# A change to a kernel

A Trainium2 kernel in raw Bass. Each change is traced through the code before it is run; then its result is given, and at the end why.

## The inputs

From the reference program:

~~~python
D_MODEL = 1024
BATCH = 1
SEQ = 1024
DEPTH = 2
DEC_BATCH = 8
DEC_SEQ = 16
PAST_LEN = 128
CHUNK = 64
N_MIXERS = 2
N_A = (DEPTH + 1) // 2
N_B = DEPTH // 2
H_A = 4
DK = D_MODEL // (2 * H_A)
DV = D_MODEL // H_A
QK_W = H_A * DK
V_W = H_A * DV
A_PROJ = 2 * QK_W + 2 * V_W + 2 * H_A
GATE_CAP = 15.0
F_BIAS = 3.0
MLP_CHUNK = 128
G_B = 4
MLP_INNER = 2 * D_MODEL
DG = MLP_INNER // G_B
D_FF = -(-8 * D_MODEL // (3 * 256)) * 256
EPS = 1e-6
kernel_name = 'hybrid_mlstm_chunkmlp_stream_step'
_drawn_inputs = setup_inputs
def setup_inputs(seed: int = 0) -> dict:
    key = jax.random.key(seed)
    ks = jax.random.split(key, 24)
    f32 = jnp.float32
    nrm = lambda k, s, sc: jax.random.normal(k, s, f32) * sc
    a_b_gate = jnp.concatenate([
        nrm(ks[8], (N_A, H_A), 0.1),
        F_BIAS + nrm(ks[9], (N_A, H_A), 0.5)], axis=-1)
    return {
        'x_prompt': nrm(ks[0], (BATCH, SEQ, D_MODEL), 1.0),
        'x_sample': nrm(ks[1], (DEC_BATCH, DEC_SEQ, D_MODEL), 1.0),
        'state_C': nrm(ks[2], (DEC_BATCH, N_A, H_A, DV, DK), 0.1),
        'state_n': nrm(ks[3], (DEC_BATCH, N_A, H_A, DK), 0.5),
        'state_m': nrm(ks[4], (DEC_BATCH, N_A, H_A), 0.5),
        'g_mix': 1.0 + nrm(ks[5], (DEPTH, D_MODEL), 0.02),
        'g_ffn': 1.0 + nrm(ks[6], (DEPTH, D_MODEL), 0.02),
        'g_final': 1.0 + nrm(ks[7], (D_MODEL,), 0.02),
        'a_w_in': nrm(ks[10], (N_A, D_MODEL, A_PROJ), D_MODEL ** -0.5),
        'a_b_gate': a_b_gate,
        'a_g_out': 1.0 + nrm(ks[11], (N_A, V_W), 0.02),
        'a_w_out': nrm(ks[12], (N_A, V_W, D_MODEL), V_W ** -0.5),
        'b_w_in': nrm(ks[13], (N_B, D_MODEL, 2 * MLP_INNER), D_MODEL ** -0.5),
        'b_g_v': 1.0 + nrm(ks[14], (N_B, MLP_INNER), 0.02),
        'b_w_s': nrm(ks[15], (N_B, G_B, MLP_CHUNK, MLP_CHUNK), MLP_CHUNK ** -0.5),
        'b_b_s': 1.0 + nrm(ks[16], (N_B, G_B, MLP_CHUNK), 0.02),
        'b_w_out': nrm(ks[17], (N_B, MLP_INNER, D_MODEL), MLP_INNER ** -0.5),
        'f_w_gu': nrm(ks[18], (DEPTH, D_MODEL, 2 * D_FF), D_MODEL ** -0.5),
        'f_w_down': nrm(ks[19], (DEPTH, D_FF, D_MODEL), D_FF ** -0.5),
    }
def setup_inputs(seed=0):
    import zlib
    import numpy as np
    out = dict(_drawn_inputs(seed))
    spreads = {}
    factors = {'g_ffn': 2.974, 'g_final': 2.865, 'a_g_out': 4.658, 'b_g_v': 2.786, 'b_b_s': 5.418}
    for name, (base, spread) in spreads.items():
        noise = np.random.default_rng([zlib.crc32(name.encode()), seed]).standard_normal(out[name].shape)
        drawn = base * np.exp(spread * noise) if base else spread * noise
        out[name] = __import__('jax').numpy.asarray(drawn.astype(out[name].dtype))
    for name, factor in factors.items():
        out[name] = (out[name] * factor).astype(out[name].dtype)
    return out
~~~

## The kernel

This version passes the check below. Parts that the changes do not touch are left out, as marked.

~~~python
from contextlib import ExitStack
import concourse.bass as bass
import concourse.mybir as mybir
from concourse.alu_op_type import AluOpType as ALU
# ... lines 5 to 10 stand in the diff
SEQ = 1024
DEC_B, DEC_S = 8, 16
NT = (SEQ + DEC_B * DEC_S) // P
NP = SEQ // P
TOK = NT * P
NG = 3
# ... lines 17 to 23 stand in the diff
CAP = 15.0
INNER = 2 * D
NF = INNER // P
G_B = 4
FPG = NF // G_B
D_FF = 2816
EPS = 1e-6
BIG = 1e30
IN_BANK = list(range(8)) + [0, 1, 2, 3] + [4, 6, 7, 3, 1, 2]
GATE_BANKS = [5, 3, 4]
ROW_PARTS = [(5, 384, 8, 1), (6, 0, 0, 3), (6, 384, 6, 1), (7, 0, 3, 3), (7, 384, 7, 1)]
ROWS_READY = [2, 4, 5]
FREE_UNITS = 5
G_OUT, G_MIX, G_FFN, G_FINAL, G_V, G_ALL = 0, KD, 3 * KD, 5 * KD, 6 * KD, 6 * KD + NF
Q_A, Q_M, Q_WI, Q_EMT, Q_WS, Q_DECAY, NQ = 0, 1, 2, 3, 4, 5, 6
class WeightPhase:
    def __init__(self, before, iterations, slots, back):
        self.base = before.end if before else 0
        self.n, self.slots = len(slots), slots
        self.end = self.base + iterations * self.n
        self.back = back
    def count(self, i, u, add=0):
        return i * self.n + (self.base + u + add)
# ... lines 47 to 92 left out
def step(i, each, add):
    return i * each + (add if type(i) is int else each + add)
def prepared(layer, i, pos):
    return step(i, N_POS, POS_LAYER * layer + pos + 1 - (N_POS - N_POS0 if type(i) is not int or i > 0 else 0))
# ... lines 97 to 101 left out
    return step(i, 12, 12 * (N_FFN - 1) * layer - 12 + 6 * kind + 3 * s + n + 1)
def loaded_raw(layer, i, which):
    return step(i, 48, 16 * (3 * N_FFN * layer + which + 1))
P_ORDER = [(g, f) for a in range(2) for g in range(NG) for f in range(KD * a, KD * (a + 1))]
BY_GROUP = [(g, k) for g in range(NG) for k in range(KD)]
U_PIECES = [(u, g) for u in range(4) for g in range(NG)]
U_PIECES_LAST = U_PIECES[:6] + [(2, 0), (2, 1), (3, 0), (3, 1), (2, 2), (3, 2)]
U_FREES = [n for n, (u, g) in enumerate(U_PIECES) if g == 0]
U_FREES_LAST = [0, 3, 6, 11]
SPLITS_AFTER = {8: 4, 9: 4, 10: 4, 11: 36}
def u_pieces(i):
    return (U_PIECES_LAST, U_FREES_LAST) if type(i) is int and i == NF // 4 - 1 else (U_PIECES, U_FREES)
def splits_after(n):
    done = sum(v for k, v in SPLITS_AFTER.items() if k < n)
    return P_ORDER[done:done + SPLITS_AFTER.get(n, 0)]
LAST_K = KD - 1
TURN_WITH = [(2, 3, 4), (3, 4, 6)]
LOWS_WITH = {**{m: m - 1 for m in range(1, 9)}, **{m: m - 3 for m in range(11, 15)}}
SUMS_WITH = {15: 0, 16: 1, 17: 2}
PLAIN_NORMS = [0, 2]
def hi_done(n, g, k):
    return KD * NG * PLAIN_NORMS.index(n) + BY_GROUP.index((g, k)) + 1
# ... lines 124 to 132 stand in the diff
def late_before(m):
    return max(n for n in range(m) if late_bank(n) == late_bank(m))
LN_DVE = [NP, 0, 2, 4, 6]
LN_ACT = [1, 3, 5, 7]
TICKETS = (["s"] * 3 + ["ctr"] * 4 + ["nt"] + ["u"] * NP + ["us"] * 4 + ["un", "cfin"]
           + ["pv"] * NT + ["o"] * 2 + ["ht"] * 4 + ["o"] + ["ht"] * 2)
BY_ACT = {"ctr", "nt", "cfin", "o"}
def ticket(name, k=0):
    return [t for t, x in enumerate(TICKETS) if x == name][k]
def taken(t):
    mine = TICKETS[t] in BY_ACT
    return sum((x in BY_ACT) == mine for x in TICKETS[:t + 1])
NTICK = len(TICKETS)
N_ACT = sum(x in BY_ACT for x in TICKETS)
N_DVE = NTICK - N_ACT
def build(nc, x_prompt, x_sample, state_C, state_n, state_m, g_mix, g_ffn, g_final,
          a_w_in, a_b_gate, a_g_out, a_w_out, b_w_in, b_g_v, b_w_s, b_b_s, b_w_out,
          f_w_gu, f_w_down,
          y_prompt, y_sample, C_prompt, n_prompt, m_prompt, C_sample, n_sample, m_sample, v_rows):
    ctx = ExitStack()
    with ctx:
        def sb(name, shape, dt=F32, stack=ctx):
            return stack.enter_context(nc.sbuf_tensor(name, shape, dt))
        def sem(name):
            return ctx.enter_context(nc.semaphore(name))
        xT = sb("xT", [P, KD, TOK])
        w_raw = [sb(f"w_raw{r}", [P, KD, P]) for r in range(2)]
        ident = sb("ident", [P, P])
# ... lines 161 to 165 left out
        with ExitStack() as part:
            sb("below_weights", [P, STAGE_WORDS], F32, part)
            eps_t = sb("eps_t", [P, 1], F32, part)
            w_hi = [sb(f"w_hi{s}", [P, KD, P], F32R, part) for s in range(3)]
# ... lines 170 to 283 left out
        ps = [ctx.enter_context(nc.psum_tensor(f"ps{b}", [P, 512], F32)) for b in range(8)]
        def bank(b, n=TG):
            return ps[b % 8][:, 0:n]
        ident_ok, const_ok = sem("ident_ok"), sem("const_ok")
        x_loaded = [sem(f"x_loaded{g}") for g in range(NG)]
        rows_loaded = sem("rows_loaded")
# ... lines 290 to 325 left out
        wd_mm, wd_add = sem("wd_mm"), sem("wd_add")
        c_loaded, n_loaded, c_stored = sem("c_loaded"), sem("n_loaded"), sem("c_stored")
        stored = sem("stored")
        g_scaled = [sem(f"g_scaled{x}") for x in range(2)]
        s_scaled = [sem(f"s_scaled{x}") for x in range(2)]
        g_silu = [sem(f"g_silu{x}") for x in range(2)]
        h_full = [sem(f"h_full{x}") for x in range(2)]
        h_his = [sem(f"h_his{x}") for x in range(2)]
        h_los = [sem(f"h_los{x}") for x in range(2)]
        d_mm = [sem(f"d_mm{x}") for x in range(2)]
        d_add = [sem(f"d_add{x}") for x in range(2)]
        bu_scaled = sem("bu_scaled")
        bv_mm, bv_gelu = sem("bv_mm"), sem("bv_gelu")
        b_loaded, b_mixed = sem("b_loaded"), sem("b_mixed")
        bw_tr, bw_copied, mix_ok = sem("bw_tr"), sem("bw_copied"), sem("mix_ok")
        ln_stat, ln_root, ln_scale = sem("ln_stat"), sem("ln_root"), sem("ln_scale")
        ln_dve, ln_act = sem("ln_dve"), sem("ln_act")
        bv_stat = sem("bv_stat")
        mx_mm, mx_act, mx_dve = sem("mx_mm"), sem("mx_act"), sem("mx_dve")
        gv_loaded, row_stored = ([sem(f"{x}{r}") for r in range(2)] for x in ("gv_loaded", "row_stored"))
        gv_done = sem("gv_done")
        bu_mm, bu_gelu, bu_gate, bu_bias = sem("bu_mm"), sem("bu_gelu"), sem("bu_gate"), sem("bu_bias")
# ... lines 348 to 354 stand in the diff
        def tiles(ap):
            return ap.rearrange("p (c t) -> p c t", c=TPG)
        def wide(t):
            return t[:, :, :].rearrange("p (k a) n -> p k (a n)", a=2)
        def quart(t, q):
            return t[..., q * QT:(q + 1) * QT]
        def left(layer, t, pos):
            half = pos % 2
            return t[W_TENSORS[layer][pos % 6 // 2]][:, KH * half:KH * (half + 1), :]
        def raw_half(c, half):
            return w_raw[c][:, KH * half:KH * (half + 1), :]
        def left_source(kind_pos):
            return [raw_half(0, 0), raw_half(0, 0), left_sum[:, :, :], raw_half(1, 0), raw_half(0, 1),
                    left_sum[:, :, :], raw_half(1, 1)][kind_pos]
        def piece_of(t, s, o):
            c, n = C_OF[o]
            return quart(t[:, c, :], 2 * s + n)
        @block.sync
        def _(sp):
            def load(phase, i, u, src, width=P):
                ahead = phase.count(i, u, -1)
                if type(ahead) is not int or ahead > 0:
                    sp.wait_ge(split, ahead)
                r = phase.raw(u)
                dst = w_raw[r][:, :, 0:width]
# ... lines 380 to 383 left out
            for g in range(NG):
# ... lines 385 to 387 left out
                if g == 0:
                    for at, src, n in ((G_MIX, g_mix.rearrange("l (k p) -> (l k) p", p=P), 2 * KD),
# ... lines 390 to 393 left out
                        sp.dma_start(gain_rows[at:at + n, :], src).then_inc(rows_loaded, 16)
# ... lines 395 to 404 left out
            def head(h):
# ... lines 406 to 408 left out
                for u, col in enumerate((h * DK, h * DK + QK_W)):
                    if u > 0 or type(h) is not int:
                        load(W_HEADS, h, u, a_in[:, :, bass.ds(col, P)])
                for u in (2, 3):
                    sp.wait_ge(split, W_HEADS.count(h, u, -1))
# ... lines 414 to 416 left out
                if type(h) is int:
# ... lines 418 to 428 left out
                if type(h) is int:
# ... lines 430 to 487 left out
            for u in range(2 * V_GROUPS):
                sp.wait_ge(split, W_BV.count(0, u, -1))
# ... lines 490 to 512 left out
            def store_rows(q):
                sp.wait_ge(gv_done, q + 1)
                sp.dma_start(v_rows.rearrange("b l s f -> (b l s) f")[:, q * RQ:(q + 1) * RQ], row_buf[q % 2])\
                    .then_inc(row_stored[q % 2], 16)
            load_gain(0)
            load_gain(1)
            for q in range(4):
                store_rows(q)
                if q < 2:
                    load_gain(q + 2)
            sp.wait_ge(row_stored[0], 32)
            sp.dma_start(bias_b[:, :, :], b_b_s.unsqueeze(0).to_broadcast([P, 1, G_B, P])
                         .rearrange("p o g t -> p (o g) t")).then_inc(b_mixed, 16)
            sp.wait_ge(mx_mm, 4 * NT)
            sp.dma_start(rstd_b[:, :], rstd_kept.to_broadcast([P, TOK])).then_inc(b_rstd_back, 16)
            with sp.Fori(1, NF // 4) as i:
                for u in range(4):
                    load_u(i, u)
            b_out = b_w_out[0].rearrange("(a k p) n -> a p k n", a=2, p=P)
            with sp.Fori(0, KD // 2) as i:
                for u in range(4):
                    load(W_BO, i, u, b_out[u % 2][:, :, bass.ds(i * (2 * P) + (u // 2) * P, P)])
# ... lines 535 to 541 stand in the diff
                dst = y_prompt[0, c * P:(c + 1) * P, :] if c < NP else y_sample.rearrange("b s d -> (b s) d")
                sp.dma_start(dst, y_out[:, c, :]).then_inc(stored, 16)
            sp.wait_ge(c_stored, 16 * 5 * H + 1)
            sp.wait_ge(stored, 16 * (2 + NT))
        @block.gpsimd
        def _(pool):
            n = 0
            def link(ins):
                nonlocal n
                n += 1
                ins.then_inc(pool_step, 1)
                pool.wait_ge(pool_step, n)
            link(nc.gpsimd.memset(ident[:, :], 0.0))
            link(nc.gpsimd.affine_select(out=ident[:, :], in_=ident[:, :], compare_op=ALU.not_equal, fill=1.0,
                                         base=0, pattern=[[-1, P]], channel_multiplier=1))
            nc.gpsimd.drain().then_inc(ident_ok, 1)
            nc.gpsimd.memset(eps_t[:, :], EPS)
            link(nc.gpsimd.memset(ones[:, :], 1.0))
            link(nc.gpsimd.affine_select(out=tri[:, :], in_=ones[:, :], compare_op=ALU.is_ge, fill=0.0,
                                         base=0, pattern=[[1, P]], channel_multiplier=-1))
            def by_stream(t):
                return t.rearrange("p (b s) -> p b s", b=DEC_B)
# ... lines 564 to 590 left out
            def split_unit(phase, i, u, slot_free=None):
                r, s = phase.raw(u), phase.slots[u]
                if slot_free is None:
                    pool.wait_ge(used, phase.count(i, u, 1 + FREE_UNITS - phase.back[u]))
# ... lines 595 to 597 left out
                nc.gpsimd.tensor_tensor(w_hi[s][:, :, :], w_raw[r][:, :, :],
                                        ones[:, :].unsqueeze(1).to_broadcast([P, KD, P]), ALU.mult)\
                    .then_inc(hi_split, 1)
                pool.wait_ge(hi_split, phase.count(i, u, 1))
                nc.gpsimd.tensor_tensor(w_lo[s][:, :, :], w_raw[r][:, :, :], w_hi[s][:, :, :].bitcast(F32),
# ... lines 603 to 605 left out
            nc.gpsimd.tensor_tensor(w_hi[s][:, :, 0:2 * H], w_raw[r][:, :, 0:2 * H],
# ... lines 607 to 609 left out
            nc.gpsimd.tensor_tensor(w_lo[s][:, :, 0:2 * H], w_raw[r][:, :, 0:2 * H],
                                    w_hi[s][:, :, 0:2 * H].bitcast(F32), ALU.subtract).then_inc(split, 1)
# ... lines 612 to 616 left out
            def ffn(layer):
                def lower(i, pos, src):
                    pool.wait_ge(left_hi, prepared(layer, i, pos))
                    nc.gpsimd.tensor_tensor(left(layer, w_lo, pos), src, left(layer, w_hi, pos).bitcast(F32),
# ... lines 621 to 666 left out
            split_unit(W_BO, 0, 1, (used, W_BO.count(0, 1, 1 + FREE_UNITS - 3)))
# ... lines 668 to 675 left out
        def _(pe):
            for _ in range(FREE_UNITS - 1):
                pe.drain().then_inc(used, 1)
            def passes(out, slot, blocks, hi, lo, first, last_one, frees=False, ready=None):
                n, total = 0, 3 * len(blocks)
                for k in blocks:
                    if ready is not None:
                        ready(k)
                    for w, x in ((w_hi, hi), (w_hi, lo), (w_lo, hi)):
# ... lines 685 to 690 left out
            def unit_piece(phase, u, g, b, norm=None, frees=None):
                def ready(k):
                    pe.wait_ge(n_lo, lo_done(norm, g, k))
                return passes(bank(b), phase.slots[u], range(KD), lambda k: tok(xn_hi[:, k, :], g),
                              lambda k: tok(xn_lo[:, k, :], g), True, True, g == 0 if frees is None else frees,
                              None if norm is None else ready)
            def spread_all(g, b=7):
                pe.wait_ge(b_diag, 1)
                pe.matmul(bank(b - g), ones[:, :], vs[:, g * TPG:(g + 1) * TPG, NF - 1, :], start=True, stop=True)\
                    .then_inc(r_sum, 1)
            def row_sums():
                for c in range(NT):
                    pe.wait_ge(summed, NG + c // TPG + 1)
                    ins = pe.matmul(ps[4][:, VW + c:VW + c + 1], rstd_b[:, c * P:(c + 1) * P], ones[:, 0:1],
                                    start=True, stop=True)
                ins.then_inc(y_sum, 1)
            def gate_piece(g):
                for k in range(KD):
                    pe.wait_ge(n_lo, lo_done(0, g, k))
                    for m, (w, x) in enumerate(((w_hi, xn_hi), (w_hi, xn_lo), (w_lo, xn_hi))):
                        ins = pe.matmul(bank(GATE_BANKS[g])[0:2 * H, :], w[W_GATES.slots[0]][:, k, 0:2 * H],
                                        tok(x[:, k, :], g), start=(k == 0 and m == 0), stop=(k == KD - 1 and m == 2))
                        if g == 0 and k == 0 and m == 0:
                            ins.then_inc(used, 1)
                ins.then_inc(gt_mm, 1)
            def turned_in(b, t=2 * NT):
                n = in_before(b, t)
                pe.wait_ge(xt_act if n % 2 else xt_dve, n // 2 + 1)
            def first_query(g):
# ... lines 720 to 728 stand in the diff
                    pe.transpose(ps[6][:, 0:G_ALL], gain_rows[:, :], ident[0:G_ALL, 0:G_ALL])\
                        .then_inc(gains_turned, 1)
                if c == 2 * TPG:
                    pe.wait_ge(split, 1)
                    turned_in(GATE_BANKS[0], 2 * c)
                    gate_piece(0)
                if c % TPG == 0:
                    pe.wait_ge(x_loaded[c // TPG], 16 * TPG)
                if c == TPG:
                    pe.wait_ge(gains_ready, 1)
                for half in range(2):
                    t = 2 * c + half
                    if t >= 8:
                        turned_in(IN_BANK[t], t)
                    for k in range(4):
                        ins = pe.transpose(ps[IN_BANK[t]][:, k * P:(k + 1) * P],
                                           x_in[:, c, (4 * half + k) * P:(4 * half + k + 1) * P], ident[:, :])
                    ins.then_inc(xt_pe, 1)
            first_query(0)
            turned_in(GATE_BANKS[1])
            gate_piece(1)
            first_query(1)
# ... lines 751 to 754 left out
            for b, at, c, count in ROW_PARTS:
                if b != GATE_BANKS[0]:
                    turned_in(b)
                ins = pe.matmul(ps[b][:, at:at + count * P], ones[:, :], dmat[:, c:c + count, :], start=True, stop=True)
# ... lines 759 to 764 left out
            def gates_turn():
                pe.wait_ge(gt_scaled, 1)
                for c in range(NT):
                    ins = pe.transpose(ps[6][:, c * 8:(c + 1) * 8], gT[0:2 * H, c * P:(c + 1) * P],
                                       ident[0:2 * H, 0:2 * H])
# ... lines 770 to 776 left out
            def gates_max():
                pe.wait_ge(gate_dve, 2)
                pe.transpose(ps[6][0:H * NT, 0:P], small[:, 2, :, :].rearrange("p h c -> p (h c)"), ident[:, :])\
                    .then_inc(gate_pe, 1)
            def gates_max_back():
                pe.wait_ge(gate_dve, 3)
                pe.transpose(ps[6][:, P:P + H * NT], aT[0:H * NT, P:2 * P], ident[0:H * NT, 0:H * NT])\
# ... lines 784 to 789 left out
            def gates_decay():
# ... lines 791 to 796 left out
                for k in range(2):
                    ins = pe.transpose(ps[7][0:n, k * P:(k + 1) * P], rows[:, k * n:(k + 1) * n], ident[:, :])
                ins.then_inc(gate_pe, 1)
            def head(h):
                first = h == 0
                def turn(n):
# ... lines 803 to 805 left out
                    for c in range(TPG):
                        ins = pe.transpose(bank(6 + n % 2)[:, c * P:(c + 1) * P], tok(kT[:, :], n)[:, c * P:(c + 1) * P],
                                           ident[:, :])
                    ins.then_inc(a_tr, 1)
                def v_half(c, half, begins):
# ... lines 811 to 816 left out
                    for k in range(KH):
                        kk = KH * half + k
                        for m, (x, w) in enumerate(((xn_hi, w_hi), (xn_lo, w_hi), (xn_hi, w_lo))):
# ... lines 820 to 826 left out
                for u in range(2):
                    pe.wait_ge(split, W_HEADS.count(h, u, 1))
# ... lines 829 to 840 left out
                for rnd, tiles_ in enumerate(V_ROUNDS):
                    for half in range(2):
                        if rnd == 0:
                            pe.wait_ge(split, W_HEADS.count(h, 2 + half, 1))
                        for c in tiles_:
# ... lines 846 to 849 left out
                            elif rnd == 0 and half == 0 and c % 2 == 0:
# ... lines 851 to 855 left out
                pe.wait_ge(split, W_HEADS.count(h, 4, 1))
# ... lines 857 to 861 left out
                def wait_bank(t):
# ... lines 863 to 867 left out
                    elif t < HEAD_O_BANK:
                        pe.wait_ge(a_vtok, h * NT + NP - 2 + t + 1)
                    elif t < HEAD_O_BANK + NG:
# ... lines 871 to 883 left out
                for k in range(4):
                    t = ticket("ctr", k)
                    wait_bank(t)
                    for b in range(2):
                        for j in range(2):
                            ins = pe.transpose(ps[t % 8][:, (2 * b + j) * P:(2 * b + j + 1) * P],
                                               c_nat[:, j, 2 * k + b, :], ident[:, :])
                    ins.then_inc(t_pe, 1)
                t = ticket("nt")
                pe.transpose(ps[t % 8][:, 0:DEC_B], n_nat[:, :], ident[0:DEC_B, 0:DEC_B]).then_inc(t_pe, 1)
# ... lines 894 to 912 left out
                for j in range(2):
                    ins = pe.transpose(ps[t % 8][:, j * P:(j + 1) * P], state[:, NP, j * P:(j + 1) * P], ident[:, :])
                ins.then_inc(t_pe, 1)
                for c in range(NT):
# ... lines 917 to 924 left out
                    elif c == NP:
# ... lines 926 to 929 left out
                pe.wait_ge(split, W_HEADS.count(h, 5, 1))
# ... lines 931 to 934 left out
                def output_turn(g):
                    pe.wait_ge(a_fac, h * 3 + (g + 2))
                    for j in range(2):
                        t = ticket("ht", 2 * g + j)
                        wait_bank(t)
                        for c in range(TPG):
                            ins = pe.transpose(bank(t)[:, c * P:(c + 1) * P],
                                               num[:, g * TPG + c, j * P:(j + 1) * P], ident[:, :])
# ... lines 943 to 949 left out
                pe.wait_ge(split, W_HEADS.count(h, 7, 1))
# ... lines 951 to 965 left out
            def ffn(layer, n, bank_free):
                hf, hl, dm, da, gs = (x[layer] for x in (h_full, h_los, d_mm, d_add, g_scaled))
                def combine(out, pos, x, s, first, last_one, ready=None):
                    for k in range(KH):
                        if ready is not None:
                            ready(k)
                        for m, (w, r) in enumerate(((w_hi, xs_hi), (w_hi, xs_lo), (w_lo, xs_hi))):
# ... lines 973 to 994 left out
                def spread_first(part):
                    pe.wait_ge(f_turned, 2 * layer + part + 1)
                    for b, at, c, count in F_SPREAD[part]:
                        pe.matmul(ps[b][:, at:at + count * P], ones[:, :], f_diag[:, c:c + count, :],
                                  start=True, stop=True).then_inc(f_spread, 1)
                def down(i, first):
                    for g in range(NG):
                        if g == 0:
                            pe.wait_ge(hl, step(i, 8, 7 if first else 5))
                        elif g == 1:
                            pe.wait_ge(hl, step(i, 8, 8))
                        for j in range(KD):
# ... lines 1007 to 1012 left out
                            elif first:
# ... lines 1014 to 1017 left out
                            for a in range(2):
                                for t, (w, r) in enumerate(((w_hi, hg_hi), (w_hi, hg_lo), (w_lo, hg_hi))):
# ... lines 1020 to 1023 left out
                for at, (c, q) in enumerate(FIRST_GATE):
# ... lines 1025 to 1029 left out
                    elif at == 5:
# ... lines 1031 to 1033 left out
                    elif at == 6:
                        pe.wait_ge(f_norm, N_SPREAD * layer + 2)
                    elif at == 7:
# ... lines 1037 to 1044 left out
                def gate_and_up(i):
                    for kind in range(2):
                        for j, s in STEPS:
# ... lines 1048 to 1052 left out
                            elif j == P3:
                                pe.wait_ge(p5_added, product(layer, i, kind, s))
                            elif j == P4:
                                pe.wait_ge(p7_added, product(layer, i, kind, s))
                            elif kind == 0:
# ... lines 1058 to 1068 left out
            def v_half(group, tiles_, h, begins=None):
                u = 2 * group + h
                pe.wait_ge(split, W_BV.count(0, u, 1))
                for c in tiles_:
                    if h == 0:
# ... lines 1074 to 1076 left out
                        elif group == 0:
# ... lines 1078 to 1082 left out
                    for k in range(KH):
# ... lines 1084 to 1086 left out
                        for m, (x, w) in enumerate(((xn_hi, w_hi), (xn_lo, w_hi), (xn_hi, w_lo))):
# ... lines 1088 to 1110 left out
            def u_piece(i, n):
                order, frees = u_pieces(i)
                u, g = order[n]
                if g == 0:
                    pe.wait_ge(split, W_BU.count(i, u, 1))
                pe.wait_ge(bu_gate, i * 12 + (n + 1))
                unit_piece(W_BU, u, g, n % 6, None, n in frees).then_inc(bu_mm, 1)
            for n in range(6):
                pe.wait_ge(bv_gelu, NT * (V_GROUPS - 1) + max(t for t in range(NT) if V_BANK[t] == n) + 1)
                u_piece(0, n)
                if n == 3:
# ... lines 1122 to 1124 left out
                    for a, src in enumerate((w_s_in, w_s_smp)):
                        for g in range(G_B):
                            ins = pe.transpose(ps[6 + a][:, g * P:(g + 1) * P], src[:, g, :], ident[:, :])
                        ins.then_inc(bw_tr, 1)
            for c in range(NT):
# ... lines 1130 to 1134 left out
                for q in range(4):
# ... lines 1136 to 1138 left out
                    elif t == 1:
# ... lines 1140 to 1152 left out
            with pe.Fori(0, KD // 2) as i:
                for u in range(4):
                    j, a = u // 2, u % 2
                    pe.wait_ge(split, W_BO.count(i, u, 1))
# ... lines 1157 to 1168 left out
            def late_down(m):
# ... lines 1170 to 1177 left out
                for a in range(2):
                    for t, (w, r) in enumerate(((w_hi, hg_hi), (w_hi, hg_lo), (w_lo, hg_hi))):
# ... lines 1180 to 1182 left out
            def late_rows(g):
                b, at = ROWS_AT[g]
                pe.wait_ge(summed, NG * 3 + g + 1)
                if g == 2:
                    pe.wait_ge(squared, NG * 3 + 8)
                for c in range(TPG):
                    parts = [rstd_f[:, (TPG * g + c) * P:(TPG * g + c + 1) * P]] if g < 2 else\
                        [sq_late[:, g, k, c * P:(c + 1) * P] for k in (0, 6, 7)]
                    for n, x in enumerate(parts):
                        ins = pe.matmul(ps[b][:, at + c:at + c + 1], x, ones[:, 0:1], start=(n == 0),
                                        stop=(n == len(parts) - 1))
                ins.then_inc(y_sum, 1)
            def late_turn(c):
                b = TURN_BANKS[c]
                ahead = [t for t in range(c) if TURN_BANKS[t] == b]
                if ahead:
                    pe.wait_ge(yt_dve, ahead[-1] + 1)
                    pe.wait_ge(yt_act, ahead[-1] + 1)
                else:
                    pe.wait_ge(d_add[1], last_pair + 8 + 1 + max(m for m in range(N_DOWN) if late_bank(m) in (b, b + 1)))
                for g, (rows, _) in enumerate(ROWS_AT):
                    if rows in (b, b + 1):
                        pe.wait_ge(y_root, g + 2)
                pe.wait_ge(d_add[1], last_pair + 8 + KD * (c // TPG) + KH)
                for half in range(2):
                    if half:
                        pe.wait_ge(n_full, KH * (c // TPG + 1))
                    for k in range(KH):
                        src = (x_gain if half else xT)[:, k, c * P:(c + 1) * P]
                        ins = pe.transpose(ps[b + half][:, k * P:(k + 1) * P], src, ident[:, :])
                    ins.then_inc(yt_pe, 1)
            for m in range(N_DOWN):
                if m == 0:
                    pe.wait_ge(h_los[1], 8 * (N_FFN - 1) + 5)
                elif m == KD:
                    pe.wait_ge(h_los[1], 8 * N_FFN)
                late_down(m)
                if m in ROWS_AFTER:
# ... lines 1221 to 1230 stand in the diff
            def norm(n, gain, added):
                for g, k in BY_GROUP:
                    added(g, k)
                    out, says = (xn_hi, n_hi) if n < 4 else (x_gain, n_full)
                    act.activation(tok(out[:, k, :], g), tok(xT[:, k, :], g), ACT.Copy,
                                   scale=gains[:, gain + k:gain + k + 1]).then_inc(says, 1)
                    if k == KD - 1:
                        act.activation(sq_late[:, g, :, :], tok(xT[:, :, :], g), ACT.Square).then_inc(squared, 1)
                act.wait_ge(y_sum, 1)
                act.activation(r_tok[:, :], ps[4][:, VW:VW + NT], ACT.Sqrt, bias=eps_t[:, :], scale=1.0 / D)\
                    .then_inc(y_root, 1)
            def adds(counter, base):
                return lambda g, k: act.wait_ge(counter, base + KD * g + k + 1)
            def row_squares(c):
                act.wait_ge(x_loaded[c // TPG], 16 * TPG)
                if c >= 2:
                    act.wait_ge(x_squared, c - 1)
                act.activation(sq_junk[c % 2], x_in[:, c, :], ACT.Square, accum_out=r_v[:, c:c + 1]).then_inc(x_squared, 1)
            for g in range(NG):
                if g == 0:
                    row_squares(0)
                    row_squares(1)
# ... lines 1253 to 1269 left out
            for n, (b, at, c, count) in enumerate(ROW_PARTS):
                act.wait_ge(row_mm, b - 4)
                act.activation(rstd_a[:, c * P:(c + count) * P], ps[b][:, at:at + count * P], ACT.Copy)\
# ... lines 1273 to 1293 left out
            def head(h):
                for c in range(NT):
# ... lines 1296 to 1298 left out
                    if type(h) is int and c == 4:
                        gates_exp()
                    if type(h) is int and c == 6:
# ... lines 1302 to 1342 left out
            def ffn(layer, n, gain, added, free):
                def round_left(i, pos, src, *slot_free):
                    act.wait_ge(*slot_free)
                    act.activation(left(layer, w_hi, pos), src, ACT.Copy).then_inc(left_hi, 1)
# ... lines 1347 to 1368 left out
                def round_sum(i, kind, j, pos, *slot_free):
                    if j == P1:
                        act.wait_ge(f_loaded[0], loaded_raw(layer, i, kind if kind < 2 else 3))
                    elif j == P6:
                        act.wait_ge(left_summed, summed_left(layer, i, kind, 3))
                    elif j == P3:
                        act.wait_ge(left_summed, summed_left(layer, i, kind, 4))
                    elif j == P4:
# ... lines 1377 to 1381 left out
                def round_ahead(i):
                    after_first = type(i) is int and i == 0
                    for j in range(6):
                        if j >= 2:
                            free = (d_mm[layer], step(i, N_DOWN, 2 * KD + KH if j < 4 else N_DOWN))
                        elif after_first:
# ... lines 1388 to 1394 left out
                def keep_p1(i, kind):
                    for s in range(2):
                        reads = final_sum(layer, i, kind - 1, s, 0)
                        if type(reads) is not int or reads > 0:
# ... lines 1399 to 1444 left out
                def spread(part):
                    for at, (b, col, c, count) in enumerate(F_SPREAD[part]):
                        act.wait_ge(f_spread, N_SPREAD * layer + 2 * part + at + 1)
                        act.activation(rstd_f[:, c * P:(c + count) * P], ps[b][:, col:col + count * P], ACT.Copy)\
# ... lines 1449 to 1497 left out
            def gelu_v(group, at, n):
                act.wait_ge(bv_mm, at * NT + (n + 1) if type(at) is not int else NT * at + n + 1)
# ... lines 1500 to 1558 left out
            def late_squares(g, k0, k1):
                added(g, k1 - 1)
                act.activation(sq_late[:, g, k0:k1, :], tok(xT[:, k0:k1, :], g), ACT.Square).then_inc(squared, 1)
            def late_root(g):
                b, at = ROWS_AT[g]
                act.wait_ge(y_sum, g + 2)
                act.activation(r_tok[:, TPG * g:TPG * (g + 1)], ps[b][:, at:at + TPG], ACT.Sqrt, bias=eps_t[:, :],
                               scale=1.0 / D).then_inc(y_root, 1)
            def scaled(c):
                act.wait_ge(y_done, c // TPG + 2)
                act.wait_ge(yt_pe, 2 * c + 2)
                act.activation(y_out[:, c, D // 2:D], ps[TURN_BANKS[c] + 1][:, :], ACT.Copy, scale=r_tok[:, c:c + 1])\
                    .then_inc(yt_act, 1)
            late_squares(0, 0, 4)
            for k in range(4, 8):
                gained(0, k)
            late_squares(0, 4, 8)
            late_squares(1, 0, 4)
            gained(1, 4)
            gained(1, 5)
            late_root(0)
            gained(1, 6)
            gained(1, 7)
            late_squares(1, 4, 8)
            scaled(0)
            scaled(1)
# ... lines 1585 to 1601 stand in the diff
            n_link = 0
            def link(ins):
                nonlocal n_link
                n_link += 1
                ins.then_inc(dve_step, 1)
                dve.wait_ge(dve_step, n_link)
            def add_up(n, g, parts=range(3)):
                sq, ss = {2: (sq_late[:, g, :, :], rstd_b),
                          4: (sq_late[:, g, :, :], rstd_f)}.get(n, (sq_ffn[g], rstd_f))
                for part in parts:
                    if part == 0:
                        dve.wait_ge(squared, NG * (n - 1) + g + 1)
                        link(dve.tensor_tensor(sq[:, 0:4, :], sq[:, 0:4, :], sq[:, 4:8, :], ALU.add))
                    elif part == 1:
                        link(dve.tensor_tensor(sq[:, 0:2, :], sq[:, 0:2, :], sq[:, 2:4, :], ALU.add))
                    else:
                        dve.tensor_tensor(tok(ss[:, :], g), sq[:, 0, :], sq[:, 1, :], ALU.add).then_inc(summed, 1)
            def add_late(g, part):
                sq = sq_late[:, g, :, :]
                if part == 0:
                    dve.wait_ge(squared, NG * 3 + 2 * (g + 1))
                    link(dve.tensor_tensor(sq[:, 0:4, :], sq[:, 0:4, :], sq[:, 4:8, :], ALU.add))
                elif part == 1:
                    link(dve.tensor_tensor(sq[:, 0:2, :], sq[:, 0:2, :], sq[:, 2:4, :], ALU.add))
                else:
                    dve.tensor_tensor(tok(rstd_f[:, :], g), sq[:, 0, :], sq[:, 1, :], ALU.add).then_inc(summed, 1)
            def add_last(part):
                sq = sq_late[:, 2, :, :]
                if part == 0:
                    dve.wait_ge(squared, NG * 3 + 5)
                    link(dve.tensor_tensor(sq[:, 0:2, :], sq[:, 0:2, :], sq[:, 2:4, :], ALU.add))
                    link(dve.tensor_tensor(sq[:, 0, :], sq[:, 0, :], sq[:, 1, :], ALU.add))
                else:
                    dve.wait_ge(squared, NG * 3 + 6)
                    link(dve.tensor_tensor(sq[:, 4, :], sq[:, 4, :], sq[:, 5, :], ALU.add))
                    dve.tensor_tensor(sq[:, 0, :], sq[:, 0, :], sq[:, 4, :], ALU.add).then_inc(summed, 1)
            def late_inverse(g):
                part = r_tok[:, TPG * g:TPG * (g + 1)]
                dve.wait_ge(y_root, g + 2)
                dve.reciprocal(part, part).then_inc(y_done, 1)
# ... lines 1642 to 1648 stand in the diff
            def late(m):
                if 9 <= m < 12:
                    add_late(0, m - 9)
                elif m == 16:
                    late_inverse(0)
# ... lines 1654 to 1663 stand in the diff
                    add_late(1, m - 18)
            def lower(n, gain, g, k):
                dve.wait_ge(n_hi, hi_done(n, g, k))
                dve.scalar_tensor_tensor(tok(xn_lo[:, k, :], g), tok(xT[:, k, :], g), gains[:, gain + k:gain + k + 1],
                                         tok(xn_hi[:, k, :], g).bitcast(F32), ALU.mult, ALU.subtract).then_inc(n_lo, 1)
            def block_lo(layer, gain, q, k):
                at = (slice(None), q // 2, block_of(k // KH, q), k % KH, slice(None))
                dve.wait_ge(x_his, 40 * layer + KD * q + k + 1)
                dve.scalar_tensor_tensor(xs_lo[at], quart(xT[:, k, :], q), gains[:, gain + k:gain + k + 1],
                                         xs_hi[at].bitcast(F32), ALU.mult, ALU.subtract).then_inc(x_los, 1)
            def turned(c):
# ... lines 1675 to 1680 stand in the diff
            for _ in range(8):
                dve.drain().then_inc(d_add[0], 1)
                dve.drain().then_inc(d_add[1], 1)
            dve.drain().then_inc(a_fac, 1)
            for c in range(TPG):
                turned(c)
            dve.wait_ge(gains_turned, 1)
            dve.tensor_copy(gains[:, :], ps[6][:, 0:G_ALL]).then_inc(gains_ready, 1)
            dve.wait_ge(gains_ready, 1)
            for g in range(NG):
                dve.wait_ge(xt_dve, TPG * (g + 1))
                for k in range(KD):
                    lower(0, G_MIX, g, k)
                    if g < NG - 1 and k in TURN_WITH[g]:
                        turned(TPG * (g + 1) + TURN_WITH[g].index(k))
            dve.wait_ge(x_root, 1)
            dve.reciprocal(r_v[:, :], r_v[:, :]).then_inc(row_inverse, 1)
            dve.wait_ge(row_inverse, 1)
            dve.tensor_tensor(dmat[:, :, :], ident[:, :].unsqueeze(1).to_broadcast([P, NT, P]),
                              r_v[:, :].unsqueeze(2).to_broadcast([P, NT, P]), ALU.mult).then_inc(row_diag, 1)
            def times_rms(out, b, g):
                return dve.tensor_tensor(out, bank(b), tok(rstd_a[:, :], g), ALU.mult)
# ... lines 1703 to 1777 left out
            def head(h):
                first_head, last_head = (type(h) is int and h == n for n in (0, H - 1))
# ... lines 1780 to 1910 left out
            def ffn(layer, n, gain):
# ... lines 1912 to 1916 left out
                def inverse(part):
# ... lines 1918 to 1921 left out
                    dve.tensor_tensor(f_diag[:, c0:c1, :], ident[:, :].unsqueeze(1).to_broadcast([P, c1 - c0, P]),
# ... lines 1923 to 1946 left out
                def add_down(i, m):
                    g, j = m // KD, m % KD
                    dve.wait_ge(d_mm[layer], step(i, N_DOWN, m + 1))
                    b = late_bank(m) if layer == 1 and type(i) is int and i == N_FFN - 1 else m
# ... lines 1951 to 2012 left out
                def body(i):
                    before_mixer = layer == 0 and type(i) is int
# ... lines 2015 to 2059 left out
                    for m in range(N_DOWN):
                        add_down(i, m)
                        if layer == 1 and type(i) is int:
# ... lines 2063 to 2079 left out
            dve.tensor_tensor(vs[:, :, NF - 1, :], ident[:, :].unsqueeze(1).to_broadcast([P, NT, P]),
# ... lines 2081 to 2128 left out
            def gate_u(i, n):
# ... lines 2130 to 2145 left out
                if not (type(i) is int and i == 0 and n < 6):
# ... lines 2147 to 2174 left out
            with dve.Fori(1, NF // 4 - 1) as i:
                for n in range(12):
                    gate_u(i, n)
            for n in range(12):
                gate_u(NF // 4 - 1, n)
                for g, f in splits_after(n):
                    dve.wait_ge(ps_hi, P_ORDER.index((g, f)) + 1)
                    dve.tensor_tensor(p_lo[:, g * TPG:(g + 1) * TPG, f, :], vs[:, g * TPG:(g + 1) * TPG, f, :],
                                      tiles(tok(p_hi[:, f, :], g)).bitcast(F32), ALU.subtract).then_inc(ps_lo, 1)
            def project(i, n):
                j, g = n // 3, n % 3
                dve.wait_ge(bo_mm, i * 6 + n + 1)
                out = tok(xT[:, :, :], g)[:, bass.ds(i * 2 + j, 1), :].rearrange("p o t -> p (o t)")
                dve.tensor_tensor(out, out, bank(n), ALU.add).then_inc(bo_add, 1)
            with dve.Fori(0, KD // 2 - 1) as i:
                for n in range(6):
                    project(i, n)
            for n in range(6):
                project(KD // 2 - 1, n)
                if 3 <= n < 5:
                    dve.wait_ge(bo_add, 6 + NG * LAST_K + n - 3 + 1)
                    for k in range(KD):
# ... lines 2197 to 2206 stand in the diff
        'f_w_gu', 'f_w_down']
_OUTS = [(1, SEQ, D), (DEC_B, DEC_S, D), (1, 1, H, DV, DK), (1, 1, H, DK), (1, 1, H),
         (DEC_B, 1, H, DV, DK), (DEC_B, 1, H, DK), (DEC_B, 1, H), (DEC_B, 1, DEC_S, INNER)]
def kernel(**inputs):
    import numpy as _np
    import concourse.bacc as _bacc
    from concourse.bass_utils import run_bass_kernel_spmd as _run
    nc = _bacc.Bacc("TRN2", target_bir_lowering=False, num_devices=1, dynamic_dma_scratch_size=64)
    arrays, args = {}, []
    for name in _INS:
        a = _np.ascontiguousarray(inputs[name])
        arrays[f"in_{name}_dram"] = a
        args.append(nc.dram_tensor(f"in_{name}_dram", a.shape, mybir.dt.from_np(a.dtype), kind="ExternalInput").ap())
    for i, shape in enumerate(_OUTS):
        args.append(nc.dram_tensor(f"out_{i}_dram", shape, F32, kind="ExternalOutput").ap())
    build(nc, *args)
    r = _run(nc, [arrays], core_ids=[0])
    return tuple(r.results[0][f"out_{i}_dram"] for i in range(len(_OUTS)))
~~~

## The check

Each version is built for the chip and then run in the instruction-level simulator with its race detector on. The run must end, and the outputs must be finite and agree with the reference within bounds. A version can fail by a data race, a semaphore race, a deadlock, NaN or inf, wrong values, a read of memory that it has not written, or a refusal by the build. The simulator fills memory that was never written with NaN and refuses most reads of bytes that still belong to an earlier tile.

## Change 1, to the kernel above

~~~diff
--- before.py
+++ after.py
@@ -5,6 +5,7 @@
 ACT = mybir.ActivationFunctionType
 F32 = mybir.dt.float32
 F32R = mybir.dt.float32r
+BF16 = mybir.dt.bfloat16
 P = 128
 D = 1024
 KD = D // P
@@ -17,7 +18,7 @@
 TG = TOK // NG
 TPG = NT // NG
 H, DK, DV = 4, 128, 256
-IDLE_TURNS = 28
+IDLE_PRODUCTS = [(512, F32R, 6), (384, F32R, 6), (256, F32R, 6), (512, BF16, 5), (384, BF16, 5)]
 STAGE_WORDS = 39296
 QK_W, V_W = H * DK, H * DV
 A_PROJ = 2 * QK_W + 2 * V_W + 2 * H
@@ -124,9 +125,9 @@
 def lo_done(n, g, k):
     return hi_done(n, g, k)
 LATE_BANKS = [0, 1, 4, 5, 6, 7]
-TURN_AFTER = {16: 0, 18: 1, 20: 2, 22: 3}
+TURN_AFTER = {16: 0, 18: 1, 20: 2}
 TURN_BANKS = [2, 2, 2, 2, 6, 0, 2, 4, 6]
-ROWS_AFTER = {14: 0, 22: 1}
+ROWS_AFTER = {14: 0}
 ROWS_AT = [(2, 0), (0, TG), (5, TG)]
 def late_bank(m):
     return m if m < 8 else LATE_BANKS[(m - 8) % 6]
@@ -348,7 +349,7 @@
         ps_hi, ps_lo = sem("ps_hi"), sem("ps_lo")
         bo_half, bo_mm, bo_add = sem("bo_half"), sem("bo_mm"), sem("bo_add")
         yt_pe, yt_act, yt_dve = sem("yt_pe"), sem("yt_act"), sem("yt_dve")
-        final_row_loaded = sem("final_row_loaded")
+        idle_zeroed = sem("idle_zeroed")
         block = ctx.enter_context(nc.Block())
         def tok(t, g):
             return t[..., g * TG:(g + 1) * TG]
@@ -535,7 +536,7 @@
             ffn(1, W_BO)
             sp.wait_ge(left_lo, prepared(1, N_FFN - 1, 7 + P3))
             sp.dma_start(final_row, g_final[0:D // 2].unsqueeze(0).to_broadcast([P, D // 2]))\
-                .then_inc(final_row_loaded, 16)
+                .then_inc(rows_loaded, 16)
             for c in range(NT):
                 sp.wait_ge(yt_act, c + 1)
                 sp.wait_ge(yt_dve, c + 1)
@@ -720,9 +721,14 @@
                 pe.wait_ge(split, W_HEADS.count(0, 0, 1))
                 turned_in(g)
                 unit_piece(W_HEADS, 0, g, g, None, g == NG - 1).then_inc(a_mm, 1)
+            idle = w_hi[0][:, :, :].rearrange("p k n -> p (k n)")
+            pe.wait_ge(idle_zeroed, 1)
+            for width, kind, count in IDLE_PRODUCTS:
+                for n in range(count):
+                    weights = idle[:, 640:640 + P] if kind is F32R else idle[:, 640:640 + P // 2].bitcast(BF16)
+                    moving = idle[:, 8:8 + width] if kind is F32R else idle[:, 8:8 + width // 2].bitcast(BF16)
+                    pe.matmul(bank(7, width), weights, moving, start=True, stop=True)
             pe.wait_ge(ident_ok, 1)
-            for n in range(IDLE_TURNS):
-                pe.transpose(ps[7][:, n % 4 * P:(n % 4 + 1) * P], ident[:, :], ident[:, :])
             for c in range(NT):
                 if c == TPG:
                     pe.wait_ge(rows_loaded, 16 * 5)
@@ -1221,10 +1227,10 @@
                     late_rows(ROWS_AFTER[m])
                 if m in TURN_AFTER:
                     late_turn(TURN_AFTER[m])
-            late_turn(4)
-            late_turn(5)
+            late_rows(1)
+            late_turn(3)
             late_rows(2)
-            for c in range(6, NT):
+            for c in range(4, NT):
                 late_turn(c)
         @block.scalar
         def _(act):
@@ -1585,17 +1591,16 @@
             scaled(2)
             late_squares(2, 0, 4)
             gained(2, 4)
+            late_squares(2, 4, 6)
             gained(2, 5)
-            late_root(1)
-            late_squares(2, 4, 6)
+            late_squares(2, 6, 7)
             gained(2, 6)
-            late_squares(2, 6, 7)
-            scaled(3)
             late_squares(2, 7, 8)
             gained(2, 7)
-            scaled(4)
+            late_root(1)
+            scaled(3)
             late_root(2)
-            for c in range(5, NT):
+            for c in range(4, NT):
                 scaled(c)
         @block.vector
         def _(dve):
@@ -1642,7 +1647,7 @@
                 dve.wait_ge(y_done, g + 2)
             def scaled(c):
                 if c == 0:
-                    dve.wait_ge(final_row_loaded, 16)
+                    dve.wait_ge(rows_loaded, 16 * 6)
                 dve.wait_ge(yt_pe, 2 * c + 1)
                 dve.scalar_tensor_tensor(y_out[:, c, 0:D // 2], ps[TURN_BANKS[c]][:, :], r_tok[:, c:c + 1], final_row,
                                          ALU.mult, ALU.mult).then_inc(yt_dve, 1)
@@ -1654,10 +1659,8 @@
                     scaled(0)
                 elif m == 18:
                     scaled(1)
-                elif m == 22:
+                elif m == 21:
                     add_last(0)
-                    late_inverse(1)
-                    scaled(3)
                 if m == 20:
                     scaled(2)
                 if 18 <= m < 21:
@@ -1675,6 +1678,7 @@
                 dve.wait_ge(xt_pe, 2 * c + 1)
                 dve.tensor_copy(xT[:, 0:4, c * P:(c + 1) * P],
                                 ps[IN_BANK[2 * c]][:, :].rearrange("p (k t) -> p k t", k=4)).then_inc(xt_dve, 1)
+            dve.memset(w_hi[0][:, :, :], 0.0).then_inc(idle_zeroed, 1)
             for _ in range(6):
                 dve.drain().then_inc(wd_add, 1)
                 dve.drain().then_inc(bo_add, 1)
@@ -2197,10 +2201,10 @@
                         block_lo(1, G_FFN + KD, n - 3, k)
             ffn(1, 3, G_FFN + KD)
             add_last(1)
-            scaled(4)
-            scaled(5)
+            late_inverse(1)
+            scaled(3)
             late_inverse(2)
-            for c in range(6, NT):
+            for c in range(4, NT):
                 scaled(c)
 _INS = ['x_prompt', 'x_sample', 'state_C', 'state_n', 'state_m', 'g_mix', 'g_ffn', 'g_final',
         'a_w_in', 'a_b_gate', 'a_g_out', 'a_w_out', 'b_w_in', 'b_g_v', 'b_w_s', 'b_b_s', 'b_w_out',
~~~

### Trace

1. Hunks in the diff's order.
   - Constants: `BF16` is new and `IDLE_TURNS` becomes `IDLE_PRODUCTS`. `TURN_AFTER` loses 22:3 and `ROWS_AFTER` loses 22:1.
   - Semaphores: `final_row_loaded` goes and `idle_zeroed` comes. The final-row DMA now increments `rows_loaded`.
   - PE start: 28 transposes into ps[7] become 28 matmuls into ps[7], reading `w_hi[0]`.
   - PE tail: `late_rows(1)`, `late_turn(3)`, `late_rows(2)`, turns 4 to 8.
   - ACT tail: the group 2 squares and gains move ahead of `late_root(1)` and `scaled(3)`.
   - DVE: the final-row wait becomes 96. `add_last(0)` moves to m=21. `late_inverse(1)` and `scaled(3)` move after `add_last(1)`. A memset of `w_hi[0]` stands at the start.

2. Shapes of the idle products. `idle` is `w_hi[0]` flattened to 1024 words per partition.
   - F32R weights are words 640:768, and the widest moving operand is 8:520.
   - BF16 weights are 64 words bitcast to 128 elements; the widest moving operand is 256 words, giving 512 elements.
   - The widest output, `bank(7, 512)`, is 512 fp32 = 2048 bytes, one bank. Each pair has matching types, and 128 rows contract.
   - The memset writes all 1024 words through the F32R tensor, so no read meets unwritten bytes.

3. Is the memset ordered before the reads? `dve.memset(w_hi[0][:, :, :], 0.0).then_inc(idle_zeroed, 1)` is met by `pe.wait_ge(idle_zeroed, 1)`. One increment and one threshold of 1, with no reset. DVE does not wait on anything from PE before it, so PE is released.

4. Can Pool overwrite `w_hi[0]` while the memset or the idle products run?
   - PE gives `used` four drains before the idle products. Called without a `slot_free`, `split_unit` waits for `count(i, u, 6 - back)`.
   - If back is 3 and `W_HEADS.base` is 1, head unit 0 needs 4, which is open at once. If unit 1 takes the same `used` wait with that back, it needs 5, which arrives with the first product of `gate_piece(0)`, behind the idle products in PE order; the Trainium skill's TensorE page says matmuls start and complete in program order.
   - So the use is ordered if slot 0 first belongs to unit 1 or later. It is not ordered if slot 0 belongs to the gates or unit 0.
   - The phase slots, backs and the gate split's waits are in left-out lines. The printed lines show no conflict, but this stays the open risk.

5. ps[7] after the idle products. The next PE writes there are the transposes for t=7, which overwrite. DVE or ACT read the bank only after `xt_pe`, and both writers are PE in program order. Every idle product has start and stop set, and its result is never read. No engine reads bank 7 before that count.

6. Reuse of `rows_loaded`. PE waits 16 * 5 = 80, and the gain layout has five sources (out, mix, ffn, final, v). The sixth DMA is issued only after SP passes `left_lo` at the end of layer 1, long after PE needed 80 for its turned gains. The sixth therefore cannot fill the first wait. DVE's 96 needs all six complete.

7. Late banks. m=14..23 use 0, 1, 4, 5, 6, 7, 0, 1, 4, 5. Row sums go to bank 2 (g=0), bank 0 from column 384 (g=1) and bank 5 from column 384 (g=2).
   - `late_rows(1)` waits `summed` 11, from `add_late(1, 2)` at m=20, which DVE issues after `add_down` for m=20, the last read of bank 0 by the additions.
   - `late_rows(2)` waits `summed` 12, from `add_last(1)` after `add_down` for 23, the last read of bank 5.
   - Neither row sum meets a DVE read of its bank.

8. Counts of `squared`. From 9, groups 0 and 1 give four, reaching 13. (2,0,4) gives 14, (2,4,6) gives 15, then 16 and 17. `add_last(0)` waits 14, `add_last(1)` waits 15, and `late_rows(2)` waits 9+8=17. The reordering keeps these positions. The moved gains write other cells of `x_gain`, and each follows an addition of at least its own k.

9. Can DVE stall at m=21? `add_last(0)` needs ACT's (2,0,4), which follows ACT `scaled(2)`. That needs `y_done` 2, given at m=16, and `yt_pe` 6, given by `late_turn(2)` after PE m=20. DVE at m=21 has already waited for PE product 21, so turn 2 has been issued. (2,0,4) itself needs the addition of m=19. No cycle. For PE, m=22 and m=23 need banks freed by additions 16 and 17, both past.

10. The end, run by hand.
    - PE after m=23: `late_rows(1)` makes `y_sum` 3. Turn 3 on banks 2/3 needs `yt_dve` and `yt_act` 3 (`scaled(2)` on both), `y_root` 2, and `n_full` 8.
    - ACT finishes squares and gains for group 2, which need only additions to m=23 and not `late_inverse(1)`. It then runs `late_root(1)`, and `y_root` is 3.
    - DVE runs `add_last(1)`, and `summed` is 12. `late_inverse(1)` sees `y_root` 3 and makes `y_done` 3. `scaled(3)` sees `yt_pe` 7.
    - PE `late_rows(2)` needs `summed` 12 and `squared` 17, neither dependent on `scaled(3)`. `y_sum` is 4.
    - ACT `scaled(3)` needs `y_done` 3 and `yt_pe` 8. `late_root(2)` then gives `y_root` 4, and DVE `late_inverse(2)` gives `y_done` 4.
    The chain closes without a circle.

11. Turns 4 to 8. Turn 4 (banks 6/7) waits past m=19. Turn 5 (banks 0/1) waits past m=21 and `y_root` 3, protecting ACT's read of the bank 0 sums. Turn 6 (banks 2/3) waits 4 on both `yt` counters and `n_full` 12. Turn 7 (banks 4/5) waits past m=23 and `y_root` 4. Turn 8 (banks 6/7) waits 5 on both, since turn 4 was there. ACT `scaled(6)` requires `y_done` 4, DVE has the same through `late_inverse(2)`. SP still stores in order of c.

12. Dropped waits. `final_row_loaded` has its single printed use replaced by 96. PE still waits `ident_ok` before the first real transpose. `late_turn(3)` is only later than before, so its sources are no less complete.

13. Weighing. The tail closes in counts, banks and order. The riskiest new access is the memset and idle reads of `w_hi[0]` against Pool's first splits. It is closed by `pe.wait_ge(idle_zeroed, 1)` on one side and, for a slot first used by head unit 1, by the `used` wait that the gate product meets, if that unit's split is called without a `slot_free` of its own. A different slot map would make it a data race, but no printed line shows that. The forecast is a pass.

Verdict before the run: it passes the check (chance of passing: 70 in 100).

### Result

The version was refused by the build.

~~~text
AssertionError: memset: ap has dtype dt.float32r, which MEMSET cannot write (the compiler back end fails NEFF generation with NCC_IXCG864, an ISA check); memset a float32 bitcast of the access pattern instead, ap.bitcast(dt.float32), which fills it with the constant's float32 bits (a float32r matmul truncates the low 12 mantissa bits of whatever the tile holds)
  line 2226, in kernel: build(nc, *args)
  line 1605, in build: @block.vector
  line 1681, in _: dve.memset(w_hi[0][:, :, :], 0.0).then_inc(idle_zeroed, 1)
~~~

## Trying a fix

The message refuses the instruction built at line 1681, `dve.memset(w_hi[0][:, :, :], 0.0).then_inc(idle_zeroed, 1)`. The tile is declared by `w_hi = [sb(f"w_hi{s}", [P, KD, P], F32R, part) for s in range(3)]`, so the memset's access pattern carries dtype float32r, which MEMSET cannot write. Lines 2226 and 1605 only locate the call. Change 1 added this memset to give the idle products written operands; step 2 took the F32R write as legal and checked only its extent. A repair has to write the same 1024 words per partition with a dtype that MEMSET accepts. A float32 bitcast at the memset does that and leaves the tile's dtype, the idle views and `idle_zeroed` alone. The other printed memsets, of `ident`, `eps_t` and `ones`, stood in the version that passed, and no other is new.

~~~diff
--- before.py
+++ after.py
@@ -1679,5 +1679,5 @@
                 dve.tensor_copy(xT[:, 0:4, c * P:(c + 1) * P],
                                 ps[IN_BANK[2 * c]][:, :].rearrange("p (k t) -> p k t", k=4)).then_inc(xt_dve, 1)
-            dve.memset(w_hi[0][:, :, :], 0.0).then_inc(idle_zeroed, 1)
+            dve.memset(w_hi[0][:, :, :].bitcast(F32), 0.0).then_inc(idle_zeroed, 1)
             for _ in range(6):
                 dve.drain().then_inc(wd_add, 1)
~~~

The float32 view covers the same bytes, and zero has the same bits in float32, float32r and bfloat16, so the refusal goes and every idle operand is written. Counts and space totals stay as they were. Two faults may have been hidden: a refusal of the BF16 views, and a race with Pool's first split into `w_hi[0]`, the open risk of step 4, which rests on the left-out slot map. That race weighs most against a pass. Chance of passing: 66 in 100.

The patched version passed the check.

The run confirms that the float32 view removes the refusal and that the BF16 views build. The check reported no race over `w_hi[0]`, so neither fault that the forecast feared appeared; the patched version was not run on a chip. The patch cures the fault, adds no order and gives up no part of the change. No other printed memset needs mending. The try asked too much in saying that a repair has to write all 1024 words with a dtype that MEMSET accepts: the idle products read only words 8 to 519 and 640 to 767, and another instruction that may write float32r would also do.

## Why change 1 failed

The rule that decides the case is the message's own: MEMSET cannot write that operand type, whatever the constant. Slicing a tile keeps the dtype given in its declaration. Before the change no printed memset wrote a `w_hi` tile. The printed writes of those tiles are Pool's `tensor_tensor` and the `act.activation` in `round_left`, and the build accepted both with these outputs.

On a chip. The build refuses this version, so no program exists and nothing reaches a chip.

The trace in hindsight. Step 2 went wrong: "The memset writes all 1024 words through the F32R tensor, so no read meets unwritten bytes." It named the output type and then tested only coverage. The types of the idle matmul operands were compared, but the memset's own operand was not tested for legality.

Before the run, the printed evidence was the `F32R` in the `w_hi` declaration and the absence of a bitcast in the new line. The code gives these tiles a float32 view elsewhere, as in `w_hi[s][:, :, :].bitcast(F32)`, but there the operand is an input, so it is only a hint.

Step 13 therefore ranked the wrong risk for the memset. Steps 6 to 11, which recount `rows_loaded`, `squared`, the banks and the tail, hold. The slot question in step 4 rested on supposed values for back and base and on unit 1 being split without a `slot_free` of its own; the slot map and that call stand in left-out lines, so the printed code does not settle it, and step 13 could call it closed only on that supposition. The patched version keeps the same reads and ordering, and its check reported no race.

To carry over. When a change adds a memset, look up the dtype of the access pattern that it writes, which is the tile's declared dtype unless a bitcast changes it: a float32r output is refused by the build, while a float32 bitcast of the same bytes is accepted.
